# A change to a kernel

A Trainium2 kernel in Tile. Each change is traced through the code before it is run; then its result is given, and at the end why.

## The inputs

From the reference program:

~~~python
D_MODEL = 1024
BATCH = 1
SEQ = 256
DEPTH = 1
MIX_WIDTH = D_MODEL
RWKV_WIDTH = MIX_WIDTH // 2
POOL_WIDTH = MIX_WIDTH - RWKV_WIDTH
HEAD_SIZE = 64
N_HEADS = RWKV_WIDTH // HEAD_SIZE
D_DECAY_LORA = max(32, int(round(1.8 * RWKV_WIDTH ** 0.5 / 32)) * 32)
D_AAA_LORA = max(32, int(round(1.8 * RWKV_WIDTH ** 0.5 / 32)) * 32)
D_GATE_LORA = max(32, int(round(0.6 * RWKV_WIDTH ** 0.8 / 32)) * 32)
POOL_WINDOWS = (2, 4, 8, 16)
N_POOL_GROUPS = len(POOL_WINDOWS)
POOL_GROUP = POOL_WIDTH // N_POOL_GROUPS
D_FF = 256 * ((8 * D_MODEL // 3 + 255) // 256)
SPLIT_SIZES = (RWKV_WIDTH, RWKV_WIDTH, RWKV_WIDTH, D_DECAY_LORA, D_AAA_LORA, D_GATE_LORA, POOL_WIDTH)
RWKV_COLS = sum(SPLIT_SIZES[:6])
IN_COLS = sum(SPLIT_SIZES)
RMS_EPS = 1e-6
GN_EPS = 64e-5
L2_EPS = 1e-12
MIX_WIDTH_2 = D_MODEL
HEAD_DIM = 64
SWA_Q_HEADS = 8
SWA_KV_HEADS = 2
SWA_GROUP = SWA_Q_HEADS // SWA_KV_HEADS
WINDOW = 128
BLOCK = 128
DIFF_HEADS = 4
DIFF_VDIM = 2 * HEAD_DIM
Q_BLOCK = 128
def setup_inputs(seed=0):
    out = dict(first_inputs(seed))
    for name, value in second_inputs(seed + 1).items():
        if name != "x":
            out[name + "_2"] = value
    return out
def setup_inputs(seed=0):
    import zlib
    import numpy as np
    out = dict(_drawn_inputs(seed))
    spreads = {}
    factors = {'w_lora_up': 5.965,
     'a0': 3.165,
     'ln_b': 2.758,
     'g_mix_2': 3.094,
     'sinks_2': 8.0,
     'g_diff_2': 5.406,
     'g_cross_2': 8.0,
     'g_mem_2': 8.0,
     'g_mlp_2': 9.703,
     'g_final_2': 7.953}
    for name, (base, spread) in spreads.items():
        noise = np.random.default_rng([zlib.crc32(name.encode()), seed]).standard_normal(out[name].shape)
        drawn = base * np.exp(spread * noise) if base else spread * noise
        out[name] = __import__('jax').numpy.asarray(drawn.astype(out[name].dtype))
    for name, factor in factors.items():
        out[name] = (out[name] * factor).astype(out[name].dtype)
    return out
~~~

## The kernel

This version passes the check below. Parts that the changes do not touch are left out, as marked.

~~~python
import math
from contextlib import ExitStack
import concourse.bass as bass
import concourse.tile as tile
from concourse import mybir
from concourse._compat import with_exitstack
F32 = mybir.dt.float32
F32R = mybir.dt.float32r
BF16 = mybir.dt.bfloat16
I32 = mybir.dt.int32
AF = mybir.ActivationFunctionType
ALU = mybir.AluOpType
AX = mybir.AxisListType
PSUM = bass.MemoryType.PSUM
DRAM = bass.MemoryType.DRAM
P = 128
S = 256
D = 1024
KC = D // P
FF = 2816
FC = FF // P
FF2 = 4096
FC2 = FF2 // P
NPAIR = 4
CH = 64
NCH = S // CH
KAPPA = math.exp(-0.5)
LAM_INIT = 0.8 - 0.6 * math.exp(-0.3 * 0)
# ... lines 29 to 35 stand in the diff
_o = 0
for _n in _VEC1024:
    PC[_n] = _o
    _o += 8
for _n in _VEC512:
    PC[_n] = _o
    _o += 4
for _n in ("mu_r", "mu_k", "mu_v"):
    PC[_n] = _o
    _o += 4
for _n, _w in (("mu_wa", 1), ("mu_g", 1), ("g_diff_2", 1), ("lams", 4), ("sinks", 8)):
    PC[_n] = _o
    _o += _w
NPC = _o
# ... lines 50 to 60 left out
NCR = _o
QC = {"wl": (0, 512), "al": (512, 1024), "gl": (1024, 1536)}
NQ = 1536
# ... lines 64 to 71 left out
T_FFN_UP = tiles_of([(0, 8)], [(128 * i, 128 * i + 128) for i in range(FC)])
T_FFN_UP1 = [(0, 4, 0, 128), (4, 4, 0, 128)] + T_FFN_UP[1:]
T_FFN_DN = tiles_of([(0, 8), (8, 8), (16, 6)], [(128 * i, 128 * i + 128) for i in range(8)])
T_WIN = tiles_of([(0, 8)], W_IN_COLS)
T_OUT = [(k0, 4, c, c + 256) for k0 in (4, 0) for c in range(0, 1024, 256)]
T_OUT2 = [(k0, 4, c, c + 256) for k0 in (0, 4) for c in range(0, 1024, 256)]
# ... lines 78 to 83 left out
)
T_CQ = tiles_of([(0, 8)], [(128 * i, 128 * i + 128) for i in range(8)])
T_CKV = tiles_of([(0, 4), (4, 4)], [(1024 + 256 * i, 1280 + 256 * i) for i in range(4)]) + tiles_of(
    [(0, 8)], [(128 * i, 128 * i + 128) for i in range(8)]
)
T_UP = tiles_of([(0, 8)], [(128 * i, 128 * i + 128) for i in range(FC2)])
T_DN = tiles_of([(8 * k, 8) for k in range(4)], [(128 * i, 128 * i + 128) for i in range(8)])
class Stream:
# ... lines 92 to 97 stand in the diff
        k0, nk, c0, c1 = self.tiles[self.at]
        self.at += 1
        w = c1 - c0
        n = nk * w
        raw = raw_pool.tile([P, WT], F32, tag="raw", name="raw")
        nc.sync.dma_start(raw[:, :n], self.ap[self.off : self.off + P * n].rearrange("(p n) -> p n", p=P))
        self.off += P * n
# ... lines 105 to 111 stand in the diff
        if not self.ready:
            self.load()
        return self.ready.pop(0)
@with_exitstack
def tile_kernel(ctx: ExitStack, tc: tile.TileContext, a, out: bass.AP, dump=None):
    nc = tc.nc
    ctx.enter_context(tc.manual_schedule(engines={mybir.EngineType.PE}))
    V, A, G, PE = nc.vector, nc.scalar, nc.gpsimd, nc.tensor
    cons = ctx.enter_context(tc.tile_pool(name="cons", bufs=1))
    act = ctx.enter_context(tc.tile_pool(name="act", bufs=3))
    tmp = ctx.enter_context(tc.tile_pool(name="tmp", bufs=2))
    wraw = ctx.enter_context(tc.tile_pool(name="wraw", bufs=3))
    whi = ctx.enter_context(tc.tile_pool(name="whi", bufs=4))
    wlo = ctx.enter_context(tc.tile_pool(name="wlo", bufs=4))
    ps_mm = ctx.enter_context(tc.tile_pool(name="ps_mm", bufs=4, space=PSUM))
    ps_sm = ctx.enter_context(tc.tile_pool(name="ps_sm", bufs=4, space=PSUM))
    dram = ctx.enter_context(tc.tile_pool(name="dram", bufs=1, space=DRAM))
    wpools = (wraw, whi, wlo)
    def bank(pool=None, name="bank"):
        pool = pool or ps_sm
        return pool.tile([P, 512], F32, tag="b", name=name)
    def mmbank():
        return bank(ps_mm, "mmb")
    par = cons.tile([P, NPC], F32, name="par")
# ... lines 136 to 138 left out
    def pv(name, j=0, w=1):
        return par[:, PC[name] + j : PC[name] + j + w]
# ... lines 141 to 153 left out
    def lookup(name, *args, **kw):
        if table["set"] != name:
            load = A.preload_act_table_set(name).ins
            for u in table["users"]:
                tc.add_manual_dep(load, u.name, NOSYNC, reason="table set")
            table.update(set=name, load=load, users=[])
        ins = A.activation(*args, **kw).ins
        tc.add_manual_dep(ins, table["load"].name, NOSYNC, reason="table set")
        table["users"].append(ins)
        return ins
    SIGTANH = "sigmoid_and_others"
# ... lines 165 to 169 left out
        lookup(LNEXP, l, mean, AF.Ln, bias=EPS[eps])
        lookup(LNEXP, y, l, AF.Exp, scale=-0.5)
# ... lines 172 to 174 left out
        V.scalar_tensor_tensor(t, mean, float(eps), y, op0=ALU.add, op1=ALU.mult)
        V.tensor_tensor(t, t, y, op=ALU.mult)
# ... lines 177 to 179 left out
    def split(dst, j, src, scale=None, lo=None):
        eng = lo or V
        hi, lo = dst[:, j, 0, :], dst[:, j, 1, :]
# ... lines 183 to 190 left out
    class SumSq:
# ... lines 192 to 195 left out
        def add(self, src, scale=None):
            split = self.split and self.at == KC - 1
            dst = self.acc
            if split:
                dst = self.last = tmp.tile([P, S], F32, tag="ss_last", name="ss_last")
            elif self.at:
                dst = tmp.tile([P, S], F32, tag="ss_sq", name="ss_sq")
# ... lines 203 to 206 left out
            else:
                t = tmp.tile([P, S], F32, tag="ss_t", name="ss_t", bufs=1)
                G.tensor_scalar(t, src, scale, None, op0=ALU.mult)
                G.tensor_tensor(dst, t, t, op=ALU.mult)
            if self.at and not split:
                self.tail = G.tensor_tensor(self.acc, self.acc, dst, op=ALU.add).ins
            self.at += 1
        def g_mean_into(self, dst, ones, first, last):
            PE.matmul(dst, lhsT=ones, rhs=self.acc, start=first, stop=last and self.last is None, skip_group_check=True)
            yield
            if self.last is not None:
                PE.matmul(dst, lhsT=ones, rhs=self.last, start=False, stop=last, skip_group_check=True)
        def mean_into(self, *args):
            for _ in self.g_mean_into(*args):
                pass
        def mean(self):
            b = bank()
            self.mean_into(b[:, :S], cgv("ones"), True, True)
            return b[:, :S]
    def mm3(dst, hi, lo, x, k, first, last):
        xh, xl = x[:, k, 0, :], x[:, k, 1, :]
# ... lines 228 to 233 stand in the diff
            k0, nk, hi, lo = st.next()
            for k in range(nk):
                mm3(dst, hi[:, k, :m], lo[:, k, :m], x, k0 + k, k0 + k == 0, k0 + k == KC - 1)
                yield
            done = k0 + nk
    def proj_tile(st, x, dst, m=P):
        for _ in g_proj(st, x, dst, m):
            pass
    class Filler:
        def __init__(self, *gens):
            self.gens = list(gens)
        def __call__(self, n):
            while n > 0 and self.gens:
                try:
                    next(self.gens[0])
                    n -= 1
                except StopIteration:
                    self.gens.pop(0)
        def drain(self):
# ... lines 253 to 259 stand in the diff
            s.add(xj, g)
    HS = CH * CH + CH
    NU = NPAIR * NCH
    def rows(d, h):
        return d[:, h, 0 : CH * CH].rearrange("u (s t) -> s u t", t=CH)
    def blocks(d):
        fl = d.rearrange("u h n -> (u h n)")
        return bass.AP(fl.tensor, fl.offset, [[HS // 4, P], [CH, 16], [1, 16]])
    def units(tl):
        return tl.rearrange("p a (c t) -> p (a c) t", t=CH)
    dZs = [dram.tile([NU, 2, HS], F32, name=f"dZ{i}") for i in range(2)]
    def zero_blocks(pool):
        zt = pool.tile([64, CH], F32, name="zt", bufs=1)
        behind(G.memset(zt, 0.0).ins, marks["pool"])
        for dZ in dZs:
            for h in range(2):
                G.dma_start(rows(dZ, h), zt[:, None, :].to_broadcast((64, NU, CH)))
    xa = new_act("xa")
    ss = SumSq()
    sg1 = Stream(nc, wpools, a["g1"], T_FFN_UP1)
    su1 = Stream(nc, wpools, a["u1"], T_FFN_UP)
    for j in range(KC):
        if j % 2 == 0:
            nc.sync.dma_start(xT[:, j : j + 2, :], a["x"][:, j : j + 2, :])
        split(xa, j, xT[:, j, :], pv("ffn1_norm", j))
        ss.add(xT[:, j, :])
        if j in (1, 3):
            sg1.load()
    su1.load()
    nc.sync.dma_start(cg, a["cg"])
    marks = {}
    def behind(ins, mark):
        tc.add_manual_dep(ins, mark.name, NOSYNC, reason="order")
    def swiglu(x, norm, sg, su, n_dn, xnew, gain, ss, mid=None, late=1, early=None):
        sd = Stream(nc, wpools, a[n_dn], T_FFN_DN)
        with tc.tile_pool(name="h", bufs=1) as hp, tc.tile_pool(name="ht", bufs=2) as ht:
# ... lines 296 to 318 stand in the diff
                    gated(f, bg, bu)
                    if early:
                        next(early, None)
# ... lines 322 to 333 stand in the diff
        b = bank()
        for t in range(2):
            PE.matmul(b[:, t : t + 1], lhsT=rs[0:1, t * P : (t + 1) * P], rhs=one1, start=True, stop=True)
        r = tmp.tile([P, 2], F32, tag=name, name=name, bufs=1)
        V.tensor_copy(r, b[:, :2])
        return r
    def g_proj_n(st, x, banks, ntile):
        for i in range(ntile):
            k0, nk, hi, lo = st.next()
            for t in range(2):
                dst = banks[t]
                for k in range(nk):
                    xh, xl = (x[:, k0 + k, s, t * P : (t + 1) * P] for s in (0, 1))
                    f, l = k0 + k == 0, k0 + k == KC - 1
                    PE.matmul(dst, lhsT=xh, rhs=hi[:, k, :], start=f, stop=False, skip_group_check=True)
                    PE.matmul(dst, lhsT=xl, rhs=hi[:, k, :], start=False, stop=False, skip_group_check=True)
                    PE.matmul(dst, lhsT=xh, rhs=lo[:, k, :], start=False, stop=l, skip_group_check=True)
                    yield
    def proj_n(st, x, banks, ntile):
        for _ in g_proj_n(st, x, banks, ntile):
# ... lines 354 to 356 left out
    def memory_operand():
        nonlocal mg
        mg = new_act("mg")
        with tc.tile_pool(name="memp", bufs=2) as mp:
# ... lines 361 to 369 left out
    def g_memory_values(st, rmN, Vm):
        for j in range(4):
            bs = [mmbank(), mmbank()]
# ... lines 373 to 380 left out
    def g_out_first(st, src, banks):
        for q in range(4):
            k0, nk, hi, lo = st.next()
# ... lines 384 to 388 left out
    def out_second(st, src, banks, scale, gain, xnew, ss):
        for q in range(4):
            k0, nk, hi, lo = st.next()
            for jj in range(2):
                for k in range(nk):
                    js = slice(jj * P, (jj + 1) * P)
                    mm3(banks[q][:, jj * S : (jj + 1) * S], hi[:, k, js], lo[:, k, js], src, k0 + k, False, k == nk - 1)
            for jj in range(2):
                j = 2 * q + jj
                residual(j, banks[q][:, jj * S : (jj + 1) * S], scale, gain(j), xnew, [(s, None) for s in ss])
    xb = new_act("xb")
    ss0, ss = ss, SumSq(split=True)
    swiglu(xa, lambda: rsqrt(ss0.mean(), 1e-6), sg1, su1, "d1", xb, lambda j: pv("mix_norm", j), [(ss, None)], early=memory_operand(), late=2)
    y = None
    xc = None
    kv_ctx = ExitStack()
    with ExitStack() as rs_ctx:
        rk = rs_ctx.enter_context(tc.tile_pool(name="rk", bufs=1))
        early = ExitStack()
        re_ = early.enter_context(tc.tile_pool(name="re", bufs=1))
        rt = early.enter_context(tc.tile_pool(name="rt", bufs=16))
        def big(name, pool=None):
            return (pool or rk).tile([P, NPAIR, S], F32, name=name)
# ... lines 412 to 422 stand in the diff
            return qm[:, QC[name][0] : QC[name][1]]
        def hmm(dst, lhsT, rhs, first=True, last=True):
            for h in range(2):
# ... lines 426 to 448 stand in the diff
        G.memset(tw[32:33], 1.0)
        sgl = re_.tile([P, S], F32, name="sgl")
        sig = re_.tile([P, 2, 512], F32, name="sig")
        pair = [{} for _ in range(NPAIR)]
        oka = rk.tile([P, NPAIR], F32, name="oka")
        G.tensor_scalar(oka, pv("k_a", 0, NPAIR), -1.0, 1.0, op0=ALU.mult, op1=ALU.add)
        def g_proj_one(nm, p):
            b = mmbank()
# ... lines 457 to 463 stand in the diff
                pair[p]["sq"] = sq
        def proj_one(nm, p):
            for _ in g_proj_one(nm, p):
                pass
        def cum_part(p):
            bcum = bank()
            cs = slice(p * P, (p + 1) * P)
            for t in range(2):
                PE.matmul(bcum[:, t * 256 : (t + 1) * 256], lhsT=sig[:, t, cs], rhs=crv("uu"), start=True, stop=True)
            cum = bcum.rearrange("p (t e s) -> p t e s", t=2, e=2)
            Di, Dv, De = t256("Di"), t256("Dv"), t256("De")
            v2 = lambda x: x.rearrange("p (t s) -> p t s", t=2)
            dm = t256("dm", NCH)
            lookup(LNEXP, v2(Di), cum[:, :, 0, :], AF.Exp, scale=-KAPPA)
            lookup(LNEXP, v2(Dv), cum[:, :, 0, :], AF.Exp, scale=KAPPA)
            lookup(LNEXP, v2(De), cum[:, :, 1, :], AF.Exp, scale=-KAPPA)
            lookup(
# ... lines 481 to 484 left out
                scale=KAPPA,
            )
            V.tensor_tensor(f[:, p, 0 : NCH - 1], c4(Di)[:, 0 : NCH - 1, CH - 1], dm[:, 1:NCH], op=ALU.mult)
            pair[p].update(Di=Di, Dv=Dv, De=De)
        def key_part(p):
            q = pair[p]
            kp = q["mu_k"]
            bs = bank()
# ... lines 493 to 502 stand in the diff
            ms = t256("ms")
            A.activation(ms, bs[:, :S], AF.Relu, bias=EPS[-L2EPS])
            rn = rsqrt(ms, L2EPS)
            kk = t256("kk")
# ... lines 507 to 515 stand in the diff
            t4 = t256("t4")
            V.scalar_tensor_tensor(t4, bs[:, S:], 64.0, vT[:, p, :], op0=ALU.mult, op1=ALU.mult)
# ... lines 518 to 551 stand in the diff
        proj_one("mu_k", 0)
        early_fill = Filler(g_proj_one("mu_r", 0), g_proj_one("mu_v", 0))
        early_fill(9)
        for t in range(2):
            bz = bank()
            PE.matmul(bz, lhsT=tw[:33, t * P : (t + 1) * P], rhs=qv("wl")[:33], start=True, stop=True)
            lookup(SIGTANH, sig[:, t, :], bz, AF.Sigmoid)
            early_fill(1)
        for p in range(NPAIR):
            cs = slice(p * P, (p + 1) * P)
# ... lines 562 to 568 stand in the diff
        early_fill.drain()
        cum_part(0)
        for p in range(NPAIR):
            if p + 1 < NPAIR:
                proj_one("mu_k", p + 1)
                key_part(p)
                proj_one("mu_r", p + 1)
                if p:
                    score_part(p - 1)
                cum_part(p + 1)
                proj_one("mu_v", p + 1)
                if p:
# ... lines 581 to 593 stand in the diff
                score_part(p - 1)
                blocks_out(0, p)
                pool_proj(1)
                form_part(p - 1)
                bonus_part(p)
                pool_proj(0)
                score_part(p)
                blocks_out(p, p + 1)
                form_part(p)
        y = new_act("y")
        early.close()
# ... lines 605 to 611 stand in the diff
        banks_out = []
        def g_wout():
            banks_out.extend(mmbank() for _ in range(4))
            yield from g_out_first(st_out, y, banks_out)
        def window_mean(g_):
            pp, win = pooled(g_), 2 << g_
            cur, sh = pp, 1
            while sh < win:
                nx = t256("pw")
                G.tensor_copy(nx[:, :sh], cur[:, :sh])
                G.tensor_tensor(nx[:, sh:], cur[:, sh:], cur[:, : S - sh], op=ALU.add)
                cur = nx
                sh *= 2
            G.tensor_tensor(cur[:, :win], cur[:, :win], crv("icnt")[:, g_ * 16 : g_ * 16 + win], op=ALU.mult)
            G.tensor_scalar(cur[:, win:], cur[:, win:], 1.0 / win, None, op0=ALU.mult)
            G.tensor_tensor(pp, cur, pp, op=ALU.subtract)
        def g_pool_mix():
            for g_ in range(4):
                bm = bank()
# ... lines 631 to 633 left out
        for g_ in range(4):
            window_mean(g_)
        st_kv = Stream(nc, wpools, a["ckv"], T_CKV)
        fill = Filler(g_memory_values(st_kv, rmN, Vm), g_pool_mix(), g_memory_keys(st_kv, rm, KmT), g_wout())
# ... lines 638 to 646 left out
        for t in range(2, 16):
            prv = pr[:, : t * t].rearrange("p (j s) -> p j s", j=t)
            V.tensor_tensor(
                prv,
                TU[:, 0:t, 0:t].rearrange("p s j -> p j s"),
                AU[:, 0:t, t][:, None, :].to_broadcast((P, t, t)),
                op=ALU.mult,
            )
            V.tensor_reduce(TU[:, t, 0:t], prv, axis=AX.X, op=ALU.add)
        GU = small(2)
        V.tensor_copy(GU, TU.rearrange("p a b -> p b a"))
        TG = []
        for dZ, src in zip(dZs, (TU, GU)):
            A.dma_start(blocks(dZ), src)
        for i, dZ in enumerate(dZs):
            t_ = tgg[:, 4 * i : 4 * i + 4]
            for h in range(2):
                A.dma_start(units(t_[h * 64 : (h + 1) * 64]), rows(dZ, h))
            TG.append(t_)
        T16, G16 = TG
        G64 = tgg[:, 8:12]
        HB = NPAIR * S // 2
        halves = [slice(0, 2), slice(2, 4)]
        def flat(tl):
# ... lines 671 to 715 stand in the diff
            return b, b[:, :S].rearrange("p (n t) -> p n t", t=CH)
        def t4(name):
            return t256(name).rearrange("p (n t) -> p n t", t=CH)
        def norm_one(c, bY):
            yc = t256("yc")
            A.copy(yc, bY[:, :S])
            def centre():
                b2 = bank()
                PE.matmul(b2[:, :S], lhsT=crv("cen"), rhs=yc, start=True, stop=True)
                ysq = t256("ysq")
                A.activation(ysq, b2[:, :S], AF.Square)
                def variance():
                    b3 = bank()
                    PE.matmul(b3[:, :S], lhsT=crv("bd"), rhs=ysq, start=True, stop=True)
                    rg = rsqrt(b3[:, :S], 64e-5)
                    cc = slice(c * CH, (c + 1) * CH)
                    yn = t256("yn")
                    V.tensor_tensor(yn, b2[:, :S], rg, op=ALU.mult)
                    ynv = yn.rearrange("p (n t) -> p n t", t=CH)
                    V.tensor_tensor(ynv, ynv, gl[:, :, cc], op=ALU.mult)
                    V.tensor_tensor(ynv, ynv, gb[:, :, cc], op=ALU.add)
                    A.copy(y[:, 0:4, 0, cc], ynv)
# ... lines 738 to 808 stand in the diff
    ssc = ss
    cosT = kvp.tile([P, S], F32, name="cosT")
    sinT = kvp.tile([P, S], F32, name="sinT")
    def rope_tables():
        with tc.tile_pool(name="rope", bufs=1) as rp:
            posi = rp.tile([P, S], I32, name="posi")
            A.dma_start(posi, a["pos"].partition_broadcast(P))
            ang = rp.tile([P, S], F32, name="ang")
            n = rp.tile([P, S], F32, name="n")
            t = rp.tile([P, S], F32, name="t")
            yield
            behind(V.tensor_copy(ang, posi).ins, marks["dve"])
            V.tensor_scalar(ang, ang, cgv("invf"), None, op0=ALU.mult)
            yield
            MAGIC = 12582912.0
            V.tensor_scalar(n, ang, 1.0 / (2 * PI), None, op0=ALU.mult)
            yield
            V.tensor_scalar(n, n, MAGIC, None, op0=ALU.add)
            yield
# ... lines 828 to 855 left out
    def difference_weight():
        with tc.tile_pool(name="lam", bufs=1) as rp:
# ... lines 858 to 868 left out
            V.tensor_scalar(gd, pv("g_diff_2"), 1.0 - LAM_INIT, None, op0=ALU.mult)
    xd = new_act("xd")
    ss, ssg = SumSq(split=True), SumSq(split=True)
# ... lines 872 to 876 left out
    with ExitStack() as at_ctx:
        ak = at_ctx.enter_context(tc.tile_pool(name="ak", bufs=1))
        at = at_ctx.enter_context(tc.tile_pool(name="at", bufs=2))
# ... lines 880 to 883 left out
        st = Stream(nc, wpools, a["win2"], T_IN2)
        def rope(b, pool, name, bufs=None):
            t1 = at.tile([P, S], F32, tag="ro1", name="ro1")
            V.tensor_tensor(t1, b[:, :S], crs, op=ALU.mult)
            t2 = at.tile([P, S], F32, tag="ro2", name="ro2")
# ... lines 889 to 907 left out
        V.tensor_tensor(crs, cosT, rho, op=ALU.mult)
        srs = ak.tile([P, S], F32, name="srs")
        V.tensor_tensor(srs, sinT, rho, op=ALU.mult)
# ... lines 911 to 932 left out
        def exps(bs, negm):
            e = at.tile([P, 2, 384], F32, tag="e", name="e")
            den = at.tile([P, 2, 2], F32, tag="den", name="den")
            for h in range(2):
                for bl_ in range(2):
                    lookup(
                        LNEXP, e[:, h, BLK[bl_]], bs[h][:, BLK[bl_]], AF.Exp,
                        bias=negm[:, h, bl_ : bl_ + 1], scale=0.125, accum_out=den[:, h, bl_ : bl_ + 1],
# ... lines 941 to 951 left out
        def swa_scores(g, q):
            bs = [scores(q, kaM, h, 0) for h in range(2)]
# ... lines 954 to 975 left out
        def swa_out(g):
            bO = mmbank()
            for h in range(2):
                pT = unit[g][h]
                sl = slice(h * 64, h * 64 + 64)
# ... lines 981 to 983 left out
        def diff_scores(h, q, kM):
            bs = [scores(q, kM, c, 1) for c in range(2)]
# ... lines 986 to 1068 left out
        st = Stream(nc, wpools, a["wout2"], T_OUT2)
# ... lines 1070 to 1088 left out
        ss = SumSq(fast=True)
        out_second(st, o2, banks, 1.0, lambda j: pv("g_cross_2", j), xe, [ss])
        o3 = new_act("o3")
        st = Stream(nc, wpools, a["cq"], T_CQ)
# ... lines 1093 to 1146 left out
        rstd = rsqrt(ss.mean(), 1e-5)
# ... lines 1148 to 1164 left out
        st = Stream(nc, wpools, a["co"], T_OUT2)
        banks = [mmbank() for _ in range(4)]
        fw = Filler(g_out_first(st, o3, banks))
# ... lines 1168 to 1176 left out
        xf = new_act("xf")
        ss = SumSq(fast=True)
        out_second(st, o3, banks, 1.0, lambda j: pv("g_mlp_2", j), xf, [ss])
    kv_ctx.close()
    with tc.tile_pool(name="h2", bufs=1) as hp, tc.tile_pool(name="ht", bufs=2) as ht:
        h = hp.tile([P, FC2, 2, S], F32R, name="h2")
        st = Stream(nc, wpools, a["up"], T_UP)
        sd = Stream(nc, wpools, a["dn"], T_DN)
# ... lines 1185 to 1200 stand in the diff
            G.tensor_tensor(h[:, f_, 1, :], hf, h[:, f_, 0, :].bitcast(F32), op=ALU.subtract)
        ss = SumSq(split=True)
        bm = bank()
# ... lines 1204 to 1217 stand in the diff
        for j0, j1, eng, q in ((0, 2, V, nc.sync), (2, 5, V, A), (5, 8, G, nc.sync)):
            js = slice(j0, j1)
            eng.tensor_tensor(og[:, 1, js, :], og[:, 0, js, :], rstd[:, None, :].to_broadcast((P, j1 - j0, S)), op=ALU.mult)
            q.dma_start(out[:, js, :], og[:, 1, js, :])
def _pack(w, tiles):
    import numpy as np
    w = w.reshape(w.shape[0] // P, P, w.shape[1])
    return np.concatenate([w[k0 : k0 + nk, :, c0:c1].transpose(1, 0, 2).reshape(-1) for k0, nk, c0, c1 in tiles])
def _constants():
# ... lines 1227 to 1229 left out
    put = lambda arr, tab, name, v: arr.__setitem__((slice(None), slice(*tab[name])), np.asarray(v, f).reshape(P, -1))
# ... lines 1231 to 1245 left out
    cr = np.zeros((P, NCR), f)
    same = (p[:, None] // 64) == (p[None, :] // 64)
# ... lines 1248 to 1255 left out
    t2 = p[None, :] % 64
# ... lines 1257 to 1261 left out
def _layout(i):
# ... lines 1263 to 1266 left out
    par = np.zeros((P, NPC), f)
    def put(name, v, rows=P):
# ... lines 1269 to 1272 left out
    mu = c("mu_shift")[0]
# ... lines 1274 to 1283 left out
    qm = np.zeros((P, NQ), f)
# ... lines 1285 to 1313 left out
    rows = np.concatenate(
# ... lines 1315 to 1339 left out
~~~

## The check

Each version is built for the chip and then run in the instruction-level simulator with its race detector on. The run must end, and the outputs must be finite and agree with the reference within bounds. A version can fail by a data race, a semaphore race, a deadlock, NaN or inf, wrong values, a read of memory that it has not written, or a refusal by the build. The simulator fills memory that was never written with NaN and refuses most reads of bytes that still belong to an earlier tile. Tile gives a tile its slot at its first write; tiles of one tag take their slots in the order in which the code first writes them, while other ready work may be reordered; a deadlock over slots is found when the kernel is built.

## Change 1, to the kernel above

~~~diff
--- before.py
+++ after.py
@@ -29,7 +29,7 @@
 PI = math.pi
 WT = 1024
 L2EPS = 1e-24 / 64
-FILL = (76, 10, 1, 1, 1, 1, 1, 2, 2, 1)
+FILL = (78, 2, 1, 1, 3, 3, 3, 2, 4)
 _VEC1024 = ["ffn1_norm", "mix_norm", "ffn2_norm", "final_norm", "g_mix_2", "g_cross_2", "g_mem_2", "g_mlp_2", "g_final_2"]
 _VEC512 = ["a0", "k_k", "k_a", "r_k", "ln_w", "ln_b", "pool_scale"]
 PC = {}
@@ -92,6 +92,7 @@
     def __init__(self, nc, pools, ap, tiles):
         self.nc, self.pools, self.ap, self.tiles = nc, pools, ap, list(tiles)
         self.at, self.off, self.ready = 0, 0, []
+        self.eng = nc.vector
     def load(self):
         nc = self.nc
         raw_pool, hi_pool, lo_pool = self.pools
@@ -105,7 +106,7 @@
         hi = hi_pool.tile([P, WT], F32R, tag="hi", name="hi")
         lo = lo_pool.tile([P, WT], F32R, tag="lo", name="lo")
         nc.scalar.copy(hi[:, :n], raw[:, :n])
-        nc.vector.tensor_tensor(lo[:, :n], raw[:, :n], hi[:, :n].bitcast(F32), op=ALU.subtract)
+        self.eng.tensor_tensor(lo[:, :n], raw[:, :n], hi[:, :n].bitcast(F32), op=ALU.subtract)
         view = lambda t: t[:, :n].rearrange("p (k c) -> p k c", k=nk)
         self.ready.append((k0, nk, view(hi), view(lo)))
     def next(self):
@@ -228,6 +229,30 @@
         PE.matmul(dst, lhsT=hi, rhs=xh, start=first, stop=False, skip_group_check=True)
         PE.matmul(dst, lhsT=hi, rhs=xl, start=False, stop=False, skip_group_check=True)
         PE.matmul(dst, lhsT=lo, rhs=xh, start=False, stop=last, skip_group_check=True)
+    def mm2(b, hi, lo, x, k, first, last):
+        PE.matmul(b, lhsT=hi, rhs=x[:, k].rearrange("p i t -> p (i t)"), start=first, stop=False, skip_group_check=True)
+        PE.matmul(b[:, :S], lhsT=lo, rhs=x[:, k, 0, :], start=False, stop=last, skip_group_check=True)
+    def both(dst, b):
+        A.copy(dst, b[:, :S])
+        V.tensor_tensor(dst, dst, b[:, S:], op=ALU.add)
+    def wide_tile(st, x, b):
+        k0, nk, hi, lo = st.next()
+        for k in range(nk):
+            mm2(b, hi[:, k, :], lo[:, k, :], x, k0 + k, k0 + k == 0, k0 + k == KC - 1)
+        if k0 + nk < KC:
+            wide_tile(st, x, b)
+    def down(st, n, x, last):
+        b = mmbank()
+        for _ in range(n):
+            k0, nk, hi, lo = st.next()
+            for k in range(k0, k0 + nk):
+                ws = hi[:, k - k0, :], lo[:, k - k0, :], x, k, k == 0, k == x.shape[1] - 1
+                if last:
+                    mm3(b[:, :S], *ws)
+                else:
+                    mm2(b, *ws)
+            yield
+        yield b[:, :S] if last else b
     def g_proj(st, x, dst, m=P):
         done = 0
         while done < KC:
@@ -253,7 +278,8 @@
             self(1 << 30)
     def residual(j, ps, scale, gain, xnew, ss, ssgain=None):
         xj = xT[:, j, :]
-        V.scalar_tensor_tensor(xj, ps, float(scale), xj, op0=ALU.mult, op1=ALU.add)
+        for i in range(0, ps.shape[1], S):
+            V.scalar_tensor_tensor(xj, ps[:, i : i + S], float(scale), xj, op0=ALU.mult, op1=ALU.add)
         if xnew is not None:
             split(xnew, j, xj, gain)
         for s, g in ss:
@@ -296,23 +322,25 @@
             h = hp.tile([P, FC, 2, S], F32R, name="h")
             def gated(f, bg, bu):
                 gt = ht.tile([P, S], F32, tag="f_g", name="f_g")
-                V.tensor_tensor(gt, bg[:, :S], rstd, op=ALU.mult)
+                both(gt, bg)
+                V.tensor_tensor(gt, gt, rstd, op=ALU.mult)
                 sl = ht.tile([P, S], F32, tag="f_s", name="f_s")
                 marks["act"] = lookup(SILU, sl, gt, AF.Silu)
                 marks["pool"] = G.tensor_tensor(sl, sl, rstd, op=ALU.mult).ins
                 hf = ht.tile([P, S], F32, tag="f_h", name="f_h")
-                marks["dve"] = V.tensor_tensor(hf, bu[:, :S], sl, op=ALU.mult).ins
+                both(hf, bu)
+                marks["dve"] = V.tensor_tensor(hf, hf, sl, op=ALU.mult).ins
                 A.copy(h[:, f, 0, :], hf)
                 G.tensor_tensor(h[:, f, 1, :], hf, h[:, f, 0, :].bitcast(F32), op=ALU.subtract)
             wait = []
             for f in range(FC):
                 bg, bu = mmbank(), bank()
-                proj_tile(sg, x, bg[:, :S])
+                wide_tile(sg, x, bg)
                 if f == late:
                     rstd = norm()
                     for w in wait:
                         gated(*w)
-                proj_tile(su, x, bu[:, :S])
+                wide_tile(su, x, bu)
                 if f < late:
                     wait.append((f, bg, bu))
                 else:
@@ -322,12 +350,9 @@
             if mid:
                 mid()
             for j in range(KC):
-                b = mmbank()
-                for _ in range(3):
-                    k0, nk, hi, lo = sd.next()
-                    for k in range(nk):
-                        mm3(b[:, :S], hi[:, k, :], lo[:, k, :], h, k0 + k, k0 + k == 0, k0 + k == FC - 1)
-                residual(j, b[:, :S], 0.5, gain(j), xnew, [(s, g(j) if g else None) for s, g in ss])
+                for b in down(sd, 3, h, j == KC - 1):
+                    pass
+                residual(j, b, 0.5, gain(j), xnew, [(s, g(j) if g else None) for s, g in ss])
     one1 = cons.tile([1, 1], F32, name="one1")
     G.memset(one1, 1.0)
     def per_token(rs, name):
@@ -412,11 +437,11 @@
         def t256(name, w=S):
             return rt.tile([P, w], F32, tag="t", name=name)
         cr = rk.tile([P, NCR], F32, name="cr")
-        A.dma_start(cr, a["cr"])
+        behind(A.dma_start(cr, a["cr"]).ins, marks["act"])
         qm = re_.tile([P, NQ], F32, name="qm")
-        A.dma_start(qm, a["qm"])
+        behind(A.dma_start(qm, a["qm"]).ins, marks["act"])
         wp = rk.tile([P, 512], F32, name="wp")
-        A.dma_start(wp, a["wp"])
+        behind(A.dma_start(wp, a["wp"]).ins, marks["act"])
         def crv(name):
             return cr[:, CR[name][0] : CR[name][1]]
         def qv(name):
@@ -426,23 +451,31 @@
                 sl = slice(h * 64, h * 64 + 64)
                 PE.matmul(dst[sl], lhsT=lhsT[sl], rhs=rhs[sl], start=first, stop=last, skip_group_check=True)
         st = Stream(nc, wpools, a["win"], T_WIN)
-        def shift(ps, np_, mu, dst):
+        omu = rk.tile([P, PC["g_diff_2"] - PC["mu_r"]], F32, name="omu")
+        G.tensor_scalar(omu, par[:, PC["mu_r"] : PC["g_diff_2"]], -1.0, 1.0, op0=ALU.mult, op1=ALU.add)
+        def shift(ps, np_, col, dst):
             p = t256("sh_p", S + 1)
             G.memset(p[:np_, 0:1], 0.0)
             V.tensor_tensor(p[:np_, 1:], ps, rstd[:np_], op=ALU.mult)
             d = t256("sh_d")
-            G.tensor_tensor(d[:np_], p[:np_, :S], p[:np_, 1:], op=ALU.subtract)
-            V.scalar_tensor_tensor(dst, d[:np_], mu, p[:np_, 1:], op0=ALU.mult, op1=ALU.add)
+            o = col - PC["mu_r"]
+            A.mul(d[:np_], p[:np_, 1:], omu[:np_, o : o + 1])
+            V.scalar_tensor_tensor(dst, p[:np_, :S], par[:np_, col : col + 1], d[:np_], op0=ALU.mult, op1=ALU.add)
         def c4(ap):
             return ap.rearrange("p (c t) -> p c t", c=NCH)
         def bc(m, n=NCH):
             return m[:, None, :].to_broadcast((P, n, m.shape[1]))
+        own = [slice(h * 64, h * 64 + 64) for h in range(2)]
+        other = own[::-1]
+        def stack(name, pool=None):
+            return (pool or rk).tile([P, 2, NPAIR, NCH, CH], F32, name=name)
+        tgg = act.tile([P, 16, S], F32, tag="act", name="tgg")
+        lr, vT = tgg[:, 0:4], tgg[:, 4:8]
         aq = [rk.tile([P, 2, S], F32, name=f"aq{p}") for p in range(NPAIR)]
-        bh, kh, vT = big("bh", re_), big("kh", re_), big("vT", re_)
+        bk = re_.tile([P, NPAIR, NCH, 2, CH], F32, name="bk")
         gl, gb = big("gl"), big("gb")
         f = rk.tile([P, NPAIR, NCH], F32, name="f")
-        Vn, Bn, Kn = big("Vn"), big("Bn"), big("Kn")
-        AbT, AkT, MbT, MkT = big("AbT"), big("AkT"), big("MbT"), big("MkT")
+        BK, SV, AA, MM = stack("BK"), stack("SV"), stack("AA"), stack("MM")
         pwa = re_.tile([P, S], F32, name="pwa")
         pgl = re_.tile([P, S], F32, name="pgl")
         tw = re_.tile([P, S], F32, name="tw")
@@ -457,7 +490,7 @@
             yield from g_proj(st, xb, b[:, :S])
             dst = vT[:, p, :] if nm == "mu_v" else t256(nm)
             pair[p][nm] = dst
-            shift(b[:, :S], P, pv(nm, p), dst)
+            shift(b[:, :S], P, PC[nm] + p, dst)
             if nm == "mu_k":
                 sq = t256("sq")
                 A.activation(sq, dst, AF.Square, scale=pv("k_k", p))
@@ -493,10 +526,11 @@
             q["bs"] = bs
             PE.matmul(bs[:, :S], lhsT=crv("bd"), rhs=q["sq"], start=True, stop=True)
             t2 = t256("t2")
-            A.activation(t2, bh[:, p, :], AF.Identity, bias=oka[:, p : p + 1], scale=pv("k_a", p))
+            A.activation(t2, lr[:, p, :], AF.Identity, bias=oka[:, p : p + 1], scale=pv("k_a", p))
             kf = t256("kf")
             V.tensor_tensor(kf, t2, kp, op=ALU.mult)
-            G.tensor_tensor(kh[:, p, :], kf, q["Dv"], op=ALU.mult)
+            for h, o in enumerate(own):
+                G.tensor_tensor(bk[o, p, :, 1 - h, :], c4(kf)[o], c4(q["Dv"])[o], op=ALU.mult)
             t3 = t256("t3")
             V.scalar_tensor_tensor(t3, q["mu_r"], pv("r_k", p), kf, op0=ALU.mult, op1=ALU.mult)
             q["t3"] = t3
@@ -507,9 +541,10 @@
             V.scalar_tensor_tensor(kk, kp, pv("k_k", p), rn, op0=ALU.mult, op1=ALU.mult)
             V.scalar_tensor_tensor(aq[p][:, 0, :], kk, -0.125, q["De"], op0=ALU.mult, op1=ALU.mult)
             t1 = t256("t1")
-            V.scalar_tensor_tensor(t1, kk, 0.125, bh[:, p, :], op0=ALU.mult, op1=ALU.mult)
-            G.tensor_tensor(bh[:, p, :], t1, q["Dv"], op=ALU.mult)
-            V.tensor_tensor(aq[p][:, 1, :], q["mu_r"], q["Di"], op=ALU.mult)
+            V.scalar_tensor_tensor(t1, kk, 0.125, lr[:, p, :], op0=ALU.mult, op1=ALU.mult)
+            for h, o in enumerate(own):
+                G.tensor_tensor(bk[o, p, :, h, :], c4(t1)[o], c4(q["Dv"])[o], op=ALU.mult)
+            G.tensor_tensor(aq[p][:, 1, :], q["mu_r"], q["Di"], op=ALU.mult)
         def bonus_part(p):
             bs = pair[p]["bs"]
             PE.matmul(bs[:, S:], lhsT=crv("bd"), rhs=pair[p]["t3"], start=True, stop=True)
@@ -518,34 +553,36 @@
             V.scalar_tensor_tensor(gb[:, p, :], t4, pv("ln_b", p), gl[:, p, :], op0=ALU.add, op1=ALU.mult)
             A.mul(gl[:, p, :], gl[:, p, :], pv("ln_w", p))
         def score_part(p):
-            bb, bk2 = bank(), bank()
             aqc = aq[p].rearrange("p e (c t) -> p e c t", c=NCH)
-            for lhs, b in ((bh, bb), (kh, bk2)):
-                bvw = b.rearrange("p (c e t) -> p c e t", c=NCH, e=2)
+            bs = [bank().rearrange("p (c e t) -> p c e t", c=NCH, e=2) for _ in own]
+            for c in range(NCH):
+                for h, o in enumerate(own):
+                    PE.matmul(bs[h][:, c], lhsT=bk[o, p, c].rearrange("p i t -> p (i t)"), rhs=aqc[o, :, c, :], start=True, stop=True, skip_group_check=True)
+            for h, bvw in enumerate(bs):
+                V.tensor_tensor(AA[:, h, p], bvw[:, :, 0, :], bc(crv("ms")), op=ALU.mult)
+                A.copy(MM[:, h, p], bvw[:, :, 1, :])
+                G.tensor_tensor(MM[:, h, p], MM[:, h, p], bc(crv("mi")), op=ALU.mult)
+        def form_part(p):
+            bs = [b.rearrange("p (i c t) -> p i c t", i=2, c=NCH) for b in (bank(), mmbank())]
+            for i in range(3):
                 for c in range(NCH):
-                    hmm(bvw[:, c], lhs[:, p, c * CH : (c + 1) * CH], aqc[:, :, c, :])
-            for b, dA, dM in ((bb, AbT, MbT), (bk2, AkT, MkT)):
-                bvw = b.rearrange("p (c e t) -> p c e t", c=NCH, e=2)
-                V.tensor_tensor(c4(dA[:, p, :]), bvw[:, :, 0, :], bc(crv("ms")), op=ALU.mult)
-                V.tensor_tensor(c4(dM[:, p, :]), bvw[:, :, 1, :], bc(crv("mi")), op=ALU.mult)
-        def form_part(p):
-            bn1, bn2 = bank(), mmbank()
-            for src, b, o in ((vT, bn2, 0), (bh, bn1, 0), (kh, bn1, S)):
-                for c in range(NCH):
-                    hmm(b[:, o + c * CH : o + (c + 1) * CH], src[:, p, c * CH : (c + 1) * CH], crv("id2"))
-            A.copy(Vn[:, p, :], bn2[:, :S])
-            A.copy(Bn[:, p, :], bn1[:, :S])
-            A.copy(Kn[:, p, :], bn1[:, S:])
+                    for h, o in enumerate(own):
+                        dst = bs[h][other[h], 1, c] if i == 2 else bs[h][own[i ^ h], 0, c]
+                        src = c4(vT[:, p, :])[o, c] if i == 2 else bk[o, p, c, i ^ h]
+                        PE.matmul(dst, lhsT=src, rhs=crv("id2")[o], start=True, stop=True, skip_group_check=True)
+            for h in range(2):
+                A.copy(BK[:, h, p], bs[h][:, 0])
+                A.copy(SV[other[h], h, p], bs[h][other[h], 1])
         dA = dram.tile([NU, 2, HS], F32, name="dA")
         def blocks_out(p0, p1):
             for h in range(2):
-                A.dma_start(rows(dA, h)[:, NCH * p0 : NCH * p1], units(AbT[h * 64 : (h + 1) * 64, p0:p1]))
+                A.dma_start(rows(dA, h)[:, NCH * p0 : NCH * p1], AA[own[h], h, p0:p1].rearrange("p a c t -> p (a c) t"))
         bwa, bgl = mmbank(), mmbank()
         proj_tile(st, xb, bwa[:64, :S], 64)
         proj_tile(st, xb, bgl[:96, :S], 96)
         rstd = rsqrt(ss.mean(), 1e-6)
-        shift(bwa[:64, :S], 64, par[:64, PC["mu_wa"] : PC["mu_wa"] + 1], pwa[:64])
-        shift(bgl[:96, :S], 96, par[:96, PC["mu_g"] : PC["mu_g"] + 1], pgl[:96])
+        shift(bwa[:64, :S], 64, PC["mu_wa"], pwa[:64])
+        shift(bgl[:96, :S], 96, PC["mu_g"], pgl[:96])
         rm = rsqrt(memss.mean(), 1e-5, name="rs_m", pool=rk)
         lookup(SIGTANH, tw[:32], pwa[:32], AF.Tanh)
         lookup(SIGTANH, sgl[:96], pgl[:96], AF.Sigmoid)
@@ -562,7 +599,7 @@
             ba = bank()
             PE.matmul(ba[:, :S], lhsT=qv("al")[32:64, cs], rhs=pwa[32:64], start=True, stop=True)
             PE.matmul(ba[:, S:], lhsT=qv("gl")[:96, cs], rhs=sgl[:96], start=True, stop=True)
-            lookup(SIGTANH, bh[:, p, :], ba[:, :S], AF.Sigmoid, bias=pv("a0", p))
+            lookup(SIGTANH, lr[:, p, :], ba[:, :S], AF.Sigmoid, bias=pv("a0", p))
             A.copy(gl[:, p, :], ba[:, S:])
             early_fill(1)
         rmN = per_token(rm, "rmN")
@@ -581,13 +618,13 @@
                     form_part(p - 1)
                 bonus_part(p)
             else:
-                tgg = act.tile([P, 16, S], F32, tag="act", name="tgg")
                 def pooled(g_):
                     return tgg[:, 8 + g_, :]
                 def pool_proj(g_):
                     b = mmbank()
                     proj_tile(st, xb, b[:, :S])
-                    V.tensor_tensor(pooled(g_), b[:, :S], rstd, op=ALU.mult)
+                    A.copy(pooled(g_), b[:, :S])
+                    G.tensor_tensor(pooled(g_), pooled(g_), rstd, op=ALU.mult)
                 pool_proj(3)
                 key_part(p)
                 pool_proj(2)
@@ -605,7 +642,6 @@
         kvp = kv_ctx.enter_context(tc.tile_pool(name="kvp", bufs=1, side="right"))
         KmT = kvp.tile([P, KC, S], F32, name="KmT")
         Vm = kvp.tile([P, 2, D], F32, name="Vm")
-        rl = rs_ctx.enter_context(tc.tile_pool(name="rl", bufs=1))
         rt = rs_ctx.enter_context(tc.tile_pool(name="rt2", bufs=8))
         r2k = rs_ctx.enter_context(tc.tile_pool(name="r2k", bufs=6))
         st_out = Stream(nc, wpools, a["wout"], T_OUT)
@@ -671,45 +707,53 @@
             return tl.rearrange("p a b -> p (a b)") if len(tl.shape) == 3 else tl
         def n8(tl):
             return flat(tl).rearrange("p (n t) -> p n t", t=CH)
+        def per_head(tl):
+            return lambda h, n: n8(tl)[own[h], n]
         def products(lhsT, rhs):
             b = bank()
             bv = b.rearrange("p (n t) -> p n t", t=CH)
             for n in range(8):
-                hmm(bv[:, n], n8(lhsT)[:, n], n8(rhs)[:, n])
+                for h, o in enumerate(own):
+                    PE.matmul(bv[o, n], lhsT=lhsT(h, n), rhs=n8(rhs)[o, n], start=True, stop=True, skip_group_check=True)
                 if n % 4 == 3:
                     fill(1)
             return b
         def half(name):
             return r2k.tile([P, HB], F32, tag="t", name=name)
-        Y16 = rl.tile([P, NPAIR, S], F32, name="Y16")
+        def u16(ap):
+            return ap.rearrange("p a c t -> p (a c) t")
+        Y16 = []
         for q in halves:
-            G.tensor_tensor(n8(Y16[:, q, :]), n8(AbT[:, q, :]), bc(crv("m16"), 8), op=ALU.mult)
-        for q in halves:
-            G.tensor_tensor(n8(AbT[:, q, :]), n8(AbT[:, q, :]), bc(crv("m32"), 8), op=ALU.mult)
+            Y16.append(half("Y16"))
+            for h, o in enumerate(own):
+                V.tensor_tensor(n8(Y16[-1])[o], u16(AA[o, h, q]), bc(crv("m16"), 8)[o], op=ALU.mult)
+        for h, o in enumerate(own):
+            G.tensor_tensor(u16(AA[o, h]), u16(AA[o, h]), bc(crv("m32"), NPAIR * NCH)[o], op=ALU.mult)
         fill(FILL[0])
+        st_kv.eng = st_out.eng = G
         P1 = []
-        for q in halves:
-            b = products(Y16[:, q, :], T16[:, q, :])
+        for i, q in enumerate(halves):
+            b = products(per_head(Y16[i]), T16[:, q, :])
             P1.append(half("P1"))
             A.copy(P1[-1], b)
         fill(FILL[1])
         T32, G32 = [], []
         for i, q in enumerate(halves):
-            b = products(P1[i], G16[:, q, :])
+            b = products(per_head(P1[i]), G16[:, q, :])
             G32.append(half("G32"))
             V.tensor_tensor(G32[i], b, flat(G16[:, q, :]), op=ALU.add)
-            b = products(G16[:, q, :], P1[i])
+            b = products(per_head(G16[:, q, :]), P1[i])
             T32.append(half("T32"))
             V.tensor_tensor(T32[i], b, flat(T16[:, q, :]), op=ALU.add)
         fill(FILL[2])
         P2 = []
         for i, q in enumerate(halves):
-            b = products(AbT[:, q, :], T32[i])
+            b = products(lambda h, n: AA[own[h], h, 2 * i + n // NCH, n % NCH, :], T32[i])
             P2.append(half("P2"))
             A.copy(P2[-1], b)
         fill(FILL[3])
         for i, q in enumerate(halves):
-            b = products(P2[i], G32[i])
+            b = products(per_head(P2[i]), G32[i])
             V.tensor_tensor(flat(G64[:, q, :]), b, G32[i], op=ALU.add)
         def half_bank():
             b = bank()
@@ -738,71 +782,63 @@
                     V.tensor_tensor(y[:, 0:4, 1, cc], ynv, y[:, 0:4, 0, cc].bitcast(F32), op=ALU.subtract)
                 return variance
             return centre
-        def scores_of_values(c):
-            b, bR = half_bank()
-            cc = slice(c * CH, (c + 1) * CH)
-            for p in range(NPAIR):
-                hmm(bR[:, p], AkT[:, p, cc], Vn[:, p, cc], p == 0, c == 0)
-            fill(1)
-            return bR
-        bR = scores_of_values(0)
+        for p in range(NPAIR):
+            for h, o in enumerate(own):
+                A.copy(AA[o, h, p], c4(aq[p][:, 0, :])[o])
         Sst = None
         centre = None
         for c in range(NCH):
             cc = slice(c * CH, (c + 1) * CH)
             more = c < NCH - 1
+            _, bR = half_bank()
+            for p in range(NPAIR):
+                for h in range(2):
+                    rows_ = slice(0, P) if Sst is not None else other[h]
+                    PE.matmul(bR[own[h], p], lhsT=AA[rows_, h, p, c], rhs=SV[rows_, h, p, c], start=True, stop=True, skip_group_check=True)
+            R = t4("R")
+            A.copy(R, bR)
+            bYf, bY = half_bank()
             if Sst is not None:
                 for p in range(NPAIR):
-                    hmm(bR[:, p], aq[p][:, 0, cc], Sst[:, p, :], False, True)
-                fill(FILL[9])
-            R = t4("R")
-            V.tensor_copy(R, bR)
-            bYf, bY = half_bank()
-            for p in range(NPAIR):
-                hmm(bY[:, p], Vn[:, p, cc], MkT[:, p, cc], p == 0, False)
-                if Sst is not None:
-                    hmm(bY[:, p], Sst[:, p, :], aq[p][:, 1, cc], False, False)
+                    hmm(bY[:, p], Sst[:, p, :], aq[p][:, 1, cc], p == 0, False)
             fill(FILL[4])
             _, bSA = half_bank()
             for p in range(NPAIR):
                 hmm(bSA[:, p], G64[:, p, cc], R[:, p])
-            SA = t4("SA")
-            V.tensor_copy(SA, bSA)
+            for h, o in enumerate(own):
+                (A.copy if h else V.tensor_copy)(SV[o, h, :, c, :], bSA[o])
             variance = centre() if centre else None
+            if more and Sst is not None:
+                Sf = t4("Sf")
+                fb = f[:, :, c][:, :, None].to_broadcast((P, NPAIR, CH))
+                G.tensor_tensor(Sf, Sst, fb, op=ALU.mult)
+            fill(FILL[5])
             if more:
-                fb = f[:, :, c][:, :, None].to_broadcast((P, NPAIR, CH))
-                if Sst is not None:
-                    Sf = t4("Sf")
-                    G.tensor_tensor(Sf, Sst, fb, op=ALU.mult)
                 _, bS = half_bank()
                 for p in range(NPAIR):
-                    hmm(bS[:, p], Kn[:, p, cc], Vn[:, p, cc], p == 0, False)
-            fill(FILL[5])
-            if more:
-                for p in range(NPAIR):
-                    hmm(bS[:, p], Bn[:, p, cc], SA[:, p], False, True)
+                    for h, o in enumerate(own):
+                        PE.matmul(bS[o, p], lhsT=BK[:, h, p, c], rhs=SV[:, h, p, c], start=True, stop=True, skip_group_check=True)
                 Snew = t4("Sst")
+                fb = f[:, :, c][:, :, None].to_broadcast((P, NPAIR, CH))
                 V.tensor_tensor(Snew, bS, fb, op=ALU.mult)
                 if Sst is not None:
                     V.tensor_tensor(Snew, Snew, Sf, op=ALU.add)
+                for h, o in enumerate(own):
+                    (A.copy if h else V.tensor_copy)(SV[o, h, :, c + 1, :], Snew[o])
             for p in range(NPAIR):
-                hmm(bY[:, p], SA[:, p], MbT[:, p, cc], False, True)
+                for h, o in enumerate(own):
+                    PE.matmul(bY[o, p], lhsT=SV[:, h, p, c], rhs=MM[:, h, p, c], start=p == 0 and Sst is None, stop=True, skip_group_check=True)
             centre = norm_one(c, bYf)
             if variance:
                 variance()
+            fill(FILL[6])
             if more:
-                bR = scores_of_values(c + 1)
                 Sst = Snew
-            fill(FILL[6])
         fill(FILL[7])
         variance = centre()
         fill(FILL[8])
         variance()
         fill.drain()
-        if dump:
-            for nm, t_ in (("gl", gl), ("gb", gb), ("AbT", AbT), ("T16", T16), ("G16", G16), ("G64", G64), ("kh", kh), ("bh", bh), ("vT", vT), ("Vn", Vn)):
-                if nm in dump:
-                    nc.sync.dma_start(dump[nm], t_)
     xc = new_act("xc")
     ss = SumSq(fast=True)
     out_second(st_out, y, banks_out, 1.0, lambda j: pv("ffn2_norm", j), xc, [ss])
@@ -1185,16 +1221,17 @@
         ahead = []
         for f_ in range(3):
             ahead.append(mmbank())
-            proj_tile(st, xf, ahead[f_][:, :S])
+            wide_tile(st, xf, ahead[f_])
         rstd = rsqrt(ss.mean(), 1e-5)
         for f_ in range(FC2):
             if f_ < 3:
                 b = ahead[f_]
             else:
                 b = mmbank()
-                proj_tile(st, xf, b[:, :S])
+                wide_tile(st, xf, b)
             u = ht.tile([P, S], F32, tag="f_g", name="u")
-            V.scalar_tensor_tensor(u, b[:, :S], 0.0, rstd, op0=ALU.max, op1=ALU.mult)
+            both(u, b)
+            V.scalar_tensor_tensor(u, u, 0.0, rstd, op0=ALU.max, op1=ALU.mult)
             hf = ht.tile([P, S], F32, tag="f_h", name="hf")
             A.activation(hf, u, AF.Square)
             A.copy(h[:, f_, 0, :], hf)
@@ -1204,14 +1241,10 @@
         g_mean = ss.g_mean_into(bm[:, :S], cgv("ones"), True, True)
         og = act.tile([P, 2, KC, S], F32, tag="act", name="og")
         for j in range(KC):
-            b = mmbank()
-            for i in range(4):
-                k0, nk, hi, lo = sd.next()
-                for k in range(nk):
-                    mm3(b[:, :S], hi[:, k, :], lo[:, k, :], h, k0 + k, k0 + k == 0, k0 + k == FC2 - 1)
+            for i, b in enumerate(down(sd, 4, h, j == KC - 1)):
                 if j == KC - 1 and i == 2:
                     next(g_mean)
-            residual(j, b[:, :S], 1.0, None, None, [(ss, None)])
+            residual(j, b, 1.0, None, None, [(ss, None)])
             A.mul(og[:, 0, j, :], xT[:, j, :], pv("g_final_2", j))
         next(g_mean, None)
         rstd = rsqrt(bm[:, :S], 1e-5)
~~~

### Trace

1. The diff, in order.
 - `FILL` becomes nine numbers.
 - `Stream` gains `eng`, the engine of the `lo` subtraction.
 - `mm2`, `both`, `wide_tile`, `down` are new: a 512-wide product into a whole bank, and its two halves added later.
 - `residual` loops over 256-column pieces.
 - `swiglu` and the last FFN use the wide forms.
 - The `cr`, `qm`, `wp` loads get order edges.
 - `shift` uses the new `omu` and ACT.
 - `tgg` is made early and holds `lr` and `vT`; `bk` replaces `bh`, `kh`; `BK`, `SV`, `AA`, `MM` replace seven tiles.
 - `key_part`, `score_part`, `form_part`, `blocks_out` and `pool_proj` follow.
 - `rl` goes, and `Y16` moves to `r2k`.
 - The chunk loop uses K=128 products; the dump goes.

2. `FILL` indices. The new text uses `FILL[0]` to `FILL[8]`, and `FILL[9]` is removed with its line. Nine entries suffice.

3. `mm2`. `x[:, k]` is [P,2,256], flattened to 512 contiguous columns: one 2 KiB bank, within the moving limit. At k=0 `start` clears the bank. The `lo` product then adds on `b[:, :S]`, where the bits are set. Columns 256..511 receive hi·xl at every k. No group inside the bank restarts. The last write of the upper half has `stop=False`; the Trainium skill says `last_mm` has no observable effect. The sum of halves is hi·xh+lo·xh+hi·xl, the three terms of `mm3`.

4. `wide_tile` and `down`. `T_FFN_UP1` begins with two 4-row tiles: k0=0 starts, then recursion takes k0=4 and k=7 stops. In `down` n is 3 (8+8+6=22=FC) or 4 (32=FC2); `k == x.shape[1] - 1` is 21 or 31. It yields None n times, then the bank, so `b` after the loop is the bank. In the last FFN i runs 0..4, and i==2 still follows the third tile. For j=7 `mm3` fills only `b[:, :S]`, which is what is yielded; otherwise `residual` takes pieces 0 and 256 from a fully written bank.

5. `both`. ACT copies `b[:, :S]` to `dst`; VectorE then reads `dst` and `b[:, S:]`, one PSUM input. The second reads the first's output, so the two engines are ordered on that bank. `u` is then max(u,0)·rstd in place. Nothing is open here.

6. `shift`. Old: d·mu + cur with d=prev−cur. New: prev·mu + cur·(1−mu). The table puts `mu_r`, `mu_k`, `mu_v`, `mu_wa`, `mu_g` directly before `g_diff_2`: 14 columns, with `mu_wa` at 12 and `mu_g` at 13. `omu` is written over all 128 partitions from `par` before use. Same value.

7. `behind(...)` on three ACT loads: `marks["act"]` was set by the first `swiglu`, earlier on ACT, and no Silu there needs `cr`. No cycle.

8. `tgg` early. Does its slot come free? Tag `act` has 3 slots: `xa`, `mg`, `xb` in write order, then `tgg` takes the slot of `xa`, whose reads ended in `swiglu`. `y` follows when the projections have finished with `xb`. Columns 0:4 (`lr`) are read last in `key_part(3)`, 4:8 (`vT`) in `form_part(3)` and `bonus_part`. `T16` and `G16` overwrite them by DMAs later in code, ordered through the tile. `pooled` uses 8..11, disjoint.

9. Layout of `bk`. For head h, slot h holds bh and slot 1−h holds kh, on partitions `own[h]`. `score_part` takes lhsT [64,128], so output rows 0-63 are slot 0 and 64-127 slot 1. For h=1 rows 64-127 (own) are bh scores and rows 0-63 kh scores; for h=0 own is also bh. Each head has its own bank, so two row tiles never meet in one bank. `AA` takes the strict mask and `MM` the other, as before.

10. `form_part`. i=0,1 give slot i^h on rows `own[i^h]`, both halves of plane 0; i=2 puts V on `other[h]` of plane 1. h=0 goes to one bank, h=1 to the other. Only the written half of plane 1 is copied. Thus `BK` holds bh on own and kh on other; `SV` other holds V. Pairings agree with `AA` and `MM`.

11. Inverse phase. `Y16` halves are [P,512] and `u16(AA[o, h, q])` is [64,8,64]; shapes agree. `r2k` has 6 slots: Y16×2, P1×2, G32[0], T32[0] fill it; G32[1] and T32[1] reuse the Y16 slots, whose readers precede; P2 reuses P1. No circle. The lambda with `i` is called at once. The m32 mask changes only own rows; P2 reads them, after which `A.copy(AA[o, h, p], ...)` replaces them by aq, held behind PE's reads by the tile's dependence.

12. Chunk loop, c=0. Does anything read `SV` own before it is written? `rows_ = other[h]` while `Sst` is None, so only V is read: h=0 uses rows 64-127 into output 0-63, h=1 the reverse. The quadrants are disjoint, as in `hmm`. R feeds bSA, which writes `SV[o, h, :, 0]`; only then do `bS` and `bY` read all 128 rows. `bY`: p=0 starts in each quadrant pair, p=1..3 find clear bits and overwrite.

13. c=1. `SV[own, ..., 1]` was given `Snew` at the end of c=0, and `AA` own holds aq, so one K=128 product is aq·S + Ak·V. Then SA overwrites that slot after R has been computed. `bY` starts with the Sst·aq1 products, `start` at p=0 only, and the later SV·MM products add. `Sst` itself remains a separate tile. `bS` scaled by f plus `Sf` is the old recurrence. c=3 skips the state; no index 4 is touched.

14. `ps_sm` slots, 4. At c>0 bR is freed by R, bY is held, bSA is freed by the copies, b2 is held until b3. With `bY` and `b2` held there remain two rolling slots. Formerly bS and bR were also held across fills; pressure falls. `g_wout` takes `mmbank` only, last in the filler.

15. Engines and space. G touches only SBUF (`MM` after the ACT copy, `pooled` after the ACT copy, the `Stream` subtraction). `rk` grows 28→32 KiB plus 56 bytes before padding; `re` shrinks 12→8 KiB; `rl` gives 4 KiB back. The totals cannot be formed from the printed lines, but growth is tiny. Lines 638-646 are not printed, so a use of `rl` there is not visible.

16. Weighing. The riskiest new access is the full-height read of `SV`, whose halves have different writers; `rows_ = slice(0, P) if Sst is not None else other[h]` and the SA copies ahead of `bS` close it. No fault stands, so the forecast is a pass, with left-out lines and SBUF space the remaining doubt.

Verdict before the run: it passes the check (chance of passing: 84 in 100).

### Result

The version passed the check.

## Why change 1 passed

A near version failed with a data race:

~~~text
PsumBankConflict: PSUM bank conflict (core 0): PE WRITE(bank_2754) and the earlier PE WRITE(bank_2754) both use PSUM bank 4, partitions 64-95, and nothing orders them: the earlier instruction is PE instruction #1383 and engine PE is only synchronized with PE instructions through #1348. PSUM collision: two Tensor Engine matmuls from different row tiles (stationary operands at SBUF partitions 64 and 0, tiling mode 64x64) write the same PSUM bank quadrant (partitions 64-127 and 64-127) without ordering. The PE array runs different row tiles of one tiling mode concurrently; on trn2 this is NRT error 1004 (PSUM_COLLISION) at 4 or more fp32 columns per matmul and silently wrong sums at 1-2 columns [cut]
~~~

From that version to this one (the hunks that bear on the fault; 5 others are left out):

~~~diff
--- before.py
+++ after.py
@@ -563,18 +564,14 @@
                 G.tensor_tensor(MM[:, h, p], MM[:, h, p], bc(crv("mi")), op=ALU.mult)
         def form_part(p):
-            bn1, bn2 = bank(), mmbank()
-            n1 = bn1.rearrange("p (h c t) -> p h c t", h=2, c=NCH)
-            for i in range(2):
+            bs = [b.rearrange("p (i c t) -> p i c t", i=2, c=NCH) for b in (bank(), mmbank())]
+            for i in range(3):
                 for c in range(NCH):
                     for h, o in enumerate(own):
-                        e = i ^ h
-                        PE.matmul(n1[own[e], h, c], lhsT=bk[o, p, c, e], rhs=crv("id2")[o], start=True, stop=True, skip_group_check=True)
-            A.copy(BK[:, :, p], n1)
-            n2 = bn2[:, :S].rearrange("p (c t) -> p c t", c=NCH)
-            for c in range(NCH):
-                for h, o in enumerate(own):
-                    PE.matmul(n2[other[h], c], lhsT=c4(vT[:, p, :])[o, c], rhs=crv("id2")[o], start=True, stop=True, skip_group_check=True)
+                        dst = bs[h][other[h], 1, c] if i == 2 else bs[h][own[i ^ h], 0, c]
+                        src = c4(vT[:, p, :])[o, c] if i == 2 else bk[o, p, c, i ^ h]
+                        PE.matmul(dst, lhsT=src, rhs=crv("id2")[o], start=True, stop=True, skip_group_check=True)
             for h in range(2):
-                A.copy(SV[other[h], h, p], n2[other[h]])
+                A.copy(BK[:, h, p], bs[h][:, 0])
+                A.copy(SV[other[h], h, p], bs[h][other[h], 1])
         dA = dram.tile([NU, 2, HS], F32, name="dA")
         def blocks_out(p0, p1):
~~~

The easiest place to break was `form_part`. Its transposes contract over 64 partitions, so the two heads use different row tiles (stationary operands at partitions 0 and 64). The passing line `dst = bs[h][other[h], 1, c] if i == 2 else bs[h][own[i ^ h], 0, c]` picks the bank by h, the source's row half. Row tile 0 therefore writes only `bs[0]` and row tile 64 only `bs[1]`, whichever output half is meant.

The near version put both heads' bk transposes in one bank: `n1[own[e], h, c]` with `e = i ^ h`. At i=0, h=0 writes partitions 0-63 and h=1 writes 64-127. At i=1 they swap, so rows at 64 write partitions 0-63 of the bank where rows at 0 wrote, and the reverse. The message names that: stationary operands at 64 and 0, both on partitions 64-127, unordered on PE. Its `bank_2754` is likely `bn1`; `n2` gives each head its own output half.

The rule is in the message and the PSUM page: two row tiles may not write one bank quadrant at once. `score_part` obeys it with a bank per head; the c=0 `bR` products with separate halves, `bR[own[h], p]` from `other[h]`.

The trace in hindsight. The forecast was right. Step 10 decided it: "h=0 goes to one bank, h=1 to the other", though it used this for layout and did not state the row-tile rule there; steps 9 and 12 did apply it, to `score_part` and `bR`. Step 16 named the `SV` read as riskiest, while the near version broke in `form_part`.

Step 13's "c=3 skips the state" holds only for the update: at c=3 the `Snew` lines under `if more:` are skipped, while the state still feeds `bR` through its copy in `SV` and `bY` through `Sst`.

Step 14's "b2 is held until b3" stops short: `V.tensor_tensor(yn, b2[:, :S], rg, op=ALU.mult)` reads `b2` after `b3` has given `rg`, so the two banks are held together. In the loop `norm_one` has copied `bY` out before `variance()` runs, so its count of slots still holds.

Step 8's slot order and step 15's space rested partly on left-out lines; the pass settles both for the build, as it does the slot question in step 14. The chip itself was not run.

To carry over. When K=64 matmuls of two heads are repacked into shared PSUM banks, list for each bank and quadrant the start partition of every stationary operand that writes it; two different starts of one tiling mode with no ordering between them is a collision.
